# A change to a kernel

A Trainium2 kernel in Tile. Each change is traced through the code before it is run; then its result is given, and at the end why.

## The inputs

From the reference program:

~~~python
D_MODEL = 1024
BATCH = 1
SEQ = 2048
DEPTH = 1
D_MIX = D_MODEL
HEAD_DIM = 64
ATTN_WIDTH = D_MIX // 2
ATTN_HEADS = ATTN_WIDTH // HEAD_DIM
CONV_DIM = D_MIX - ATTN_WIDTH
CONV_GROUPS = 8
CONV_K = 3
D_FF = 2816
BLOCK_Q = 128
EPS = 1e-6
N_MOD = 6
IN_SPLITS = (ATTN_WIDTH, 2 * ATTN_WIDTH, 3 * ATTN_WIDTH, 3 * ATTN_WIDTH + ATTN_HEADS,
             3 * ATTN_WIDTH + ATTN_HEADS + CONV_DIM, 3 * ATTN_WIDTH + ATTN_HEADS + 2 * CONV_DIM)
D_IN = 3 * ATTN_WIDTH + ATTN_HEADS + 3 * CONV_DIM
kernel_name = "hymba_fox_shortconv_convffn_adaln"
_drawn_inputs = setup_inputs
def setup_inputs(seed: int = 0) -> dict:
    key = jax.random.key(seed)
    ks = jax.random.split(key, 16)
    f32 = jnp.float32
    nrm = lambda k, shape, std: jax.random.normal(k, shape, f32) * std
    return {
        "x": nrm(ks[0], (BATCH, SEQ, D_MODEL), 1.0),
        "c": nrm(ks[1], (BATCH, D_MODEL), 1.0),
        "w_ada": nrm(ks[2], (DEPTH, D_MODEL, N_MOD * D_MODEL), 0.5 * D_MODEL ** -0.5),
        "b_ada": nrm(ks[3], (DEPTH, N_MOD * D_MODEL), 0.02),
        "norm1_g": 1.0 + nrm(ks[4], (DEPTH, D_MODEL), 0.02),
        "w_in": nrm(ks[5], (DEPTH, D_MODEL, D_IN), D_MODEL ** -0.5),
        "b_forget": jax.random.uniform(ks[6], (DEPTH, ATTN_HEADS), f32, 1.0, 4.0),
        "q_norm_g": 1.0 + nrm(ks[7], (DEPTH, HEAD_DIM), 0.02),
        "k_norm_g": 1.0 + nrm(ks[8], (DEPTH, HEAD_DIM), 0.02),
        "conv_mix_w": nrm(ks[9], (DEPTH, CONV_K, CONV_DIM), CONV_K ** -0.5),
        "w_out": nrm(ks[10], (DEPTH, D_MIX, D_MODEL), D_MIX ** -0.5),
        "norm2_g": 1.0 + nrm(ks[11], (DEPTH, D_MODEL), 0.02),
        "w_up": nrm(ks[12], (DEPTH, D_MODEL, 2 * D_FF), D_MODEL ** -0.5),
        "ffn_conv_w": nrm(ks[13], (DEPTH, CONV_K, 2 * D_FF), CONV_K ** -0.5),
        "w_down": nrm(ks[14], (DEPTH, D_FF, D_MODEL), D_FF ** -0.5),
    }
def setup_inputs(seed=0):
    import zlib
    import numpy as np
    out = dict(_drawn_inputs(seed))
    spreads = {}
    factors = {'norm1_g': 6.038,
     'q_norm_g': 200.0,
     'k_norm_g': 200.0,
     'norm2_g': 63.172,
     'b_forget': 57.136}
    for name, (base, spread) in spreads.items():
        noise = np.random.default_rng([zlib.crc32(name.encode()), seed]).standard_normal(out[name].shape)
        drawn = base * np.exp(spread * noise) if base else spread * noise
        out[name] = __import__('jax').numpy.asarray(drawn.astype(out[name].dtype))
    for name, factor in factors.items():
        out[name] = (out[name] * factor).astype(out[name].dtype)
    return out
~~~

## The kernel

This version passes the check below. Parts that the changes do not touch are left out, as marked.

~~~python
from contextlib import ExitStack
from itertools import chain
import concourse.bass as bass
import concourse.tile as tile
from concourse import mybir
from concourse.masks import make_identity
from concourse._compat import with_exitstack
F32 = mybir.dt.float32
F32R = mybir.dt.float32r
F16 = mybir.dt.float16
BF16 = mybir.dt.bfloat16
I32 = mybir.dt.int32
AF = mybir.ActivationFunctionType
ALU = mybir.AluOpType
AX = mybir.AxisListType
PSUM = bass.MemoryType.PSUM
DRAM = bass.MemoryType.DRAM
P = 128
S = 2048
D = 1024
H = 8
DH = 64
AW = 512
CD = 512
DFF = 2816
# ... lines 26 to 31 stand in the diff
WU = (NT + 1) * P
WB = 9
LEAD = 1
GROUP = 2
MID = 7
HS = 1.0
LINES = 528
NTEMP = 7
@with_exitstack
def kernel_body(
    ctx: ExitStack,
    tc: tile.TileContext,
    x: bass.AP,
    c: bass.AP,
    w_ada: bass.AP,
    b_ada: bass.AP,
    norm1_g: bass.AP,
    w_in: bass.AP,
# ... lines 50 to 57 left out
    w_down: bass.AP,
    out: bass.AP,
):
    nc = tc.nc
    V, A, G, T = nc.vector, nc.scalar, nc.gpsimd, nc.tensor
    x, c, out = x[0], c[0:1], out[0]
    w_ada, b_ada, w_in, w_out, w_up, w_down = w_ada[0], b_ada[0:1], w_in[0], w_out[0], w_up[0], w_down[0]
    b_forget, ffn_conv_w, conv_mix_w = b_forget[0:1], ffn_conv_w[0], conv_mix_w[0]
    const = ctx.enter_context(tc.tile_pool(name="const", bufs=1))
    edge = ctx.enter_context(tc.tile_pool(name="edge", bufs=1, side="right"))
    edge.tile([P, 120], F32, name="edge")
    dram = ctx.enter_context(tc.tile_pool(name="dram", bufs=1, space=DRAM))
    q_hi = dram.tile([P, 4, S], F16, name="q_hi")
    q_lo = dram.tile([P, 4, S], F16, name="q_lo")
    k_hi = dram.tile([P, 4, S], F16, name="k_hi")
    k_lo = dram.tile([P, 4, S], F16, name="k_lo")
    v_sc = dram.tile([S, AW], F32, name="v_sc")
    v16_sc = dram.tile([4, S, 2, P], F16, name="v16_sc")
    nf_sc = dram.tile([H, S], F32, name="nf_sc")
# ... lines 77 to 83 stand in the diff
    V.tensor_copy(ident_b, ident)
    ones = const.tile([P, P], F32, name="ones")
    V.memset(ones, 1.0)
    maskb = const.tile([P, P], BF16, name="maskb")
    V.memset(maskb, 0.0)
    G.affine_select(out=maskb, in_=maskb, pattern=[[-1, P]], compare_op=ALU.is_ge, fill=NEG, base=0, channel_multiplier=1)
    cst = const.tile([P, P], F32, name="cst")
    g2n = const.tile([P, KD], F32, name="g2n")
    fcw = const.tile([P, 132], F32, name="fcw")
    a1 = const.tile([P, KD], F32, name="a1")
    sh1 = const.tile([P, KD], F32, name="sh1")
    a2 = const.tile([P, KD], F32, name="a2")
    sh2 = const.tile([P, KD], F32, name="sh2")
    cact = const.tile([P, KD], F32, name="cact")
    gq = const.tile([P, 2], F32, name="gq")
    qk = cst[:, 96:102]
    rg = cst[:, 104:112]
    gates = const.tile([P, 2 * D], F32, name="gates")
    halo = const.tile([P, 2 * NPAIR, 2], F32, name="halo")
    G.memset(halo, 0.0)
# ... lines 104 to 108 left out
    def rsqrt_steps(pool, v, n, tag):
# ... lines 110 to 112 left out
        yield V.tensor_scalar(b, v.bitcast(I32), 1, None, op0=ALU.logical_shift_right)
        yield V.tensor_scalar(y.bitcast(I32), b, -1.0, 1597463007.0, op0=ALU.mult, op1=ALU.add)
        yield V.tensor_scalar(v, v, -0.5, None, op0=ALU.mult)
        for it in range(3):
            yield V.tensor_tensor(t, y, y, op=ALU.mult)
            yield V.tensor_tensor(t, t, v, op=ALU.mult)
            yield V.scalar_tensor_tensor(v if it == 2 else y, t, 1.5, y, op0=ALU.add, op1=ALU.mult)
    def rsqrt(*args):
        for _ in rsqrt_steps(*args):
            pass
    def pool_copy(dst, src):
        G.tensor_scalar(dst, src, 1.0, 0.0, op0=ALU.mult, op1=ALU.add)
    K = tc.keep_in_program_order
    def mm3(acc, ah, al, bh, bl, first, last, pin=True):
        for a, b, st, sp in ((ah, bh, first, False), (ah, bl, False, False), (al, bh, False, last)):
            ins = T.matmul(acc, lhsT=a, rhs=b, start=st, stop=sp)
            if pin:
                K(ins)
    st = ExitStack()
    end = ctx.enter_context(ExitStack())
    with ExitStack() as ph:
        hap = tc.tile_pool(name="ha", bufs=1, side="right")
        ha = hap.__enter__()
        wpool = ph.enter_context(tc.tile_pool(name="wpool", bufs=8))
        ps_t = ph.enter_context(tc.tile_pool(name="ps_t", bufs=2, space=PSUM))
        ps_m = ph.enter_context(tc.tile_pool(name="ps_m", bufs=6, space=PSUM))
        h_hi = [[None] * 4 for _ in range(KD)]
        h_lo = [[None] * 4 for _ in range(KD)]
        def alloc_h(pool, chunks):
            for k in range(KD):
                for i in chunks:
                    h_hi[k][i] = pool.tile([P, 512], F32R, name=f"hh{k}_{i}")
                    h_lo[k][i] = pool.tile([P, 512], F32R, name=f"hl{k}_{i}")
        alloc_h(ha, (0, 1))
        def w_slice(src, shape):
            raw = wpool.tile(shape, F32, tag="wr", name="wr", bufs=4)
            nc.sync.dma_start(raw, src)
            return w_split(raw, shape)
        def w_split(raw, shape, eng=V):
            hi, lo = [
                wpool.tile([P, LINES], F32R, tag=t, name=t)[:, 0 : AW + H] if shape[1] == AW + H else wpool.tile(shape, F32R, tag=t, name=t)
                for t in ("wh", "wl")
            ]
            A.activation(hi, raw, AF.Copy)
            eng.tensor_tensor(lo, raw, hi.bitcast(F32), op=ALU.subtract)
            return hi, lo
        with ExitStack() as pa:
            ap = pa.enter_context(tc.tile_pool(name="ap", bufs=1, side="right"))
# ... lines 161 to 167 left out
            rows = lambda v: v.rearrange("a (r k) -> (a r) k", k=P)
            nc.sync.dma_start(sm[64:72, :], rows(c))
            nc.sync.dma_start(sm[0:48, :], rows(b_ada))
            nc.sync.dma_start(sm[48:56, :], rows(norm1_g))
            x_t = []
            def load_x(ch):
                for i in range(4 * ch, 4 * ch + 4):
                    x_t.append((wap_pool if ch == 1 else ap).tile([P, D], F32, tag="x", name="x_t", bufs=4))
# ... lines 176 to 178 left out
            T.transpose(pt[:, 0:P], sm, ident)
# ... lines 180 to 182 left out
            A.activation(ce, cc, AF.Exp, scale=-1.0)
            V.tensor_scalar(ce, ce, 1.0, None, op0=ALU.add)
# ... lines 185 to 187 left out
            V.scalar_tensor_tensor(bg, cst[:, KD : 2 * KD], 1.0, cst[:, 48:56], op0=ALU.add, op1=ALU.mult)
            wv = []
            def modulation(j, other=()):
                other = iter(other)
                pmod = ps_t.tile([P, 512], F32, tag="tr", name="pmod")
                wa = wap_pool.tile([P, KD, 2 * P], F32, tag="wa", name="wa")
                for s in range(2):
                    nc.sync.dma_start(
                        wa[:, :, s * P : (s + 1) * P],
                        w_ada[:, s * D + j * P : s * D + (j + 1) * P].rearrange("(k p) n -> p k n", p=P),
                    )
                raw = wap_pool.tile([P, LINES], F32, tag="wvr", name="wvr", bufs=4)[:, 0 : AW + H]
                nc.sync.dma_start(raw, w_in[j * P : (j + 1) * P, 2 * AW : 3 * AW + H])
                acc = [wap_pool.tile([P, 2 * P], F32, tag=f"mo{e}", name="acc", bufs=2) for e in range(2)]
                for k in range(KD):
                    a = acc[k % 2]
                    if k < 2:
                        K(V.tensor_scalar(a, wa[:, k, :], cact[:, k : k + 1], None, op0=ALU.mult))
                    else:
                        K(V.scalar_tensor_tensor(a, wa[:, k, :], cact[:, k : k + 1], a, op0=ALU.mult, op1=ALU.add))
                    for _ in range(2):
                        for ins in other:
                            K(ins)
                            break
                for ins in other:
                    K(ins)
                for s in range(2):
                    for e in range(2):
                        K(T.matmul(
                            pmod[:, s : s + 1], lhsT=acc[e][:, s * P : (s + 1) * P], rhs=ones[:, 0:1], start=e == 0, stop=e == 1
                        ))
                K(A.activation(sh1[:, j : j + 1], pmod[:, 0:1], AF.Identity, bias=cst[:, j : j + 1]))
                K(A.activation(
# ... lines 221 to 223 left out
                wv.append(w_split(raw, [P, AW + H]))
            def normalize(ch):
                ss = ap.tile([P, 16], F32, tag="ss", name="ss", bufs=2)[:, 0:4]
                for t in range(4):
                    i = ch * 4 + t
                    junk = ap.tile([P, D], BF16, tag="junk", name="junk")
                    K(A.activation(junk, x_t[i], AF.Square, accum_out=ss[:, t : t + 1]))
                yield V.tensor_scalar(ss, ss, 1.0 / D, EPS, op0=ALU.mult, op1=ALU.add)
                yield from rsqrt_steps(ap, ss, 4, "r")
                for t in range(4):
                    i = ch * 4 + t
                    if ch < 1 and t % 2:
                        G.tensor_scalar(x_t[i], x_t[i], ss[:, t : t + 1], 0.0, op0=ALU.mult, op1=ALU.add)
                    else:
                        K(V.tensor_scalar(x_t[i], x_t[i], ss[:, t : t + 1], None, op0=ALU.mult))
            def transpose_in(ch, k):
                pt = ps_t.tile([P, 512], F32, tag="tr", name="pt")
                for t in range(4):
                    K(T.transpose(pt[:, t * P : (t + 1) * P], x_t[ch * 4 + t][:, k * P : (k + 1) * P], ident))
                hf32 = ap.tile([P, 512], F32, tag="hf", name="hf32", bufs=2)
                K(A.activation(hf32, pt, AF.Identity, bias=sh1[:, k : k + 1], scale=a1[:, k : k + 1]))
                if ch:
                    pool_copy(h_hi[k][ch], hf32)
                else:
                    K(A.activation(h_hi[k][ch], hf32, AF.Copy))
                rest = lambda: K(V.tensor_tensor(h_lo[k][ch], hf32, h_hi[k][ch].bitcast(F32), op=ALU.subtract))
# ... lines 250 to 252 left out
            def value_products(pv, ch, t, k):
                ah, al = h_hi[k][ch][:, t * P : (t + 1) * P], h_lo[k][ch][:, t * P : (t + 1) * P]
                for n in range(2):
                    bh, bl = wv[k][0][:, n * 260 : (n + 1) * 260], wv[k][1][:, n * 260 : (n + 1) * 260]
                    mm3(pv[n][:, 0:260], ah, al, bh, bl, k == 0, k == KD - 1)
# ... lines 258 to 260 left out
            early = [[ps_m.tile([P, 512], F32, tag="mm", name="pv") for _ in range(2)] for _ in range(3)]
            for k in range(KD + 2):
# ... lines 263 to 268 left out
                if k == KD - 1:
# ... lines 270 to 272 left out
                    next(norms)
# ... lines 274 to 278 left out
            nc.sync.dma_start(sm3[56:64, :], rows(norm2_g))
            nc.sync.dma_start(sm3[72:84, :], rows(conv_mix_w))
            for i, g in enumerate((q_norm_g, k_norm_g)):
                for j in range(2):
                    nc.sync.dma_start(sm3[84 + i : 85 + i, j * DH : (j + 1) * DH], g)
            fr = rows(ffn_conv_w)
            nc.sync.dma_start(sm2, fr[0:P, :])
            nc.sync.dma_start(sm3[86:90, :], fr[P:132, :])
            for ch in range(4):
# ... lines 288 to 290 left out
                if ch == 2:
                    load_x(3)
                    for g, col in ((0, 2 * D), (1, 5 * D)):
                        nc.sync.dma_start(gates[:, g * D : (g + 1) * D], b_ada[0, col : col + D].partition_broadcast(P))
                for t in range(4):
# ... lines 296 to 300 left out
                    else:
                        pv = [ps_m.tile([P, 512], F32, tag="mm", name="pv") for _ in range(2)]
                        for k in range(KD):
                            value_products(pv, ch, t, k)
                            first = {3: 1, 6: 2, 11: 3}
                            if i in first and k >= 4:
                                transpose_in(first[i], k - 4)
                            elif i - 1 in first and k < 4:
                                transpose_in(first[i - 1], k + 4)
                            elif (i, k) == (4, 4):
# ... lines 311 to 315 left out
                    K(A.activation(vt[:, 0:260], pv[0][:, 0:260], AF.Copy))
# ... lines 317 to 329 left out
        bp = ph.enter_context(tc.tile_pool(name="bp", bufs=2))
# ... lines 331 to 336 left out
        V.tensor_tensor(e_, e_, f2, op=ALU.max)
        A.activation(e_, e_, AF.Exp, scale=-1.0)
        V.tensor_scalar(s_, e_, 2.0, None, op0=ALU.add)
        V.reciprocal(s_, s_)
        V.tensor_tensor(s_, s_, e_, op=ALU.mult)
        V.tensor_tensor(e_, s_, s_, op=ALU.mult)
# ... lines 343 to 345 left out
        V.scalar_tensor_tensor(p_, p_, 1.0, s_, op0=ALU.add, op1=ALU.mult)
        V.tensor_scalar(e_, f2, 0.0, None, op0=ALU.min)
        V.scalar_tensor_tensor(f2, p_, -2.0, e_, op0=ALU.mult, op1=ALU.add)
        tri = bp.tile(n, F32, tag="p_", name="tri", bufs=1)
        G.affine_select(out=tri, in_=ones, pattern=[[1, P]], compare_op=ALU.is_ge, fill=0.0, base=0, channel_multiplier=-1)
# ... lines 351 to 431 left out
        def project(w, col, gain, dst_hi, dst_lo, hooks, lull, following):
# ... lines 433 to 447 left out
            for i in range(NT):
                ch, t = divmod(i, 4)
                acc = ps_m.tile([P, 512], F32, tag="mm", name="acc")
# ... lines 451 to 488 left out
        def modulate(m):
            col, q = ((3, 0), (4, 1), (2, 2), (5, 3))[m // 4][0] * D, m % 4
            acc = bp.tile([P, 256], F32, tag="mo", name="mo", bufs=2)
# ... lines 492 to 512 left out
            def rows():
# ... lines 514 to 569 left out
        def load_head(h):
            pr, r0 = h // 2, (h % 2) * DH
            r1 = r0 + DH
            tiles, steps = [], []
# ... lines 574 to 584 left out
        for j in range(4):
# ... lines 586 to 589 left out
            for ch in range(4):
                if j == 3 and ch == 2:
                    hap.__exit__(None, None, None)
                    sp = st.enter_context(tc.tile_pool(name="sp", bufs=2, side="right"))
                    head, steps = load_head(0)
# ... lines 595 to 597 left out
                for name in ("x", "c", "b"):
                    pr[name] = ps_m.tile([P, 512], F32, tag="mm", name="pr")
                    for k in range(KD):
                        wh, wl = w[name][k // 4]
# ... lines 602 to 630 left out
    fb = end.enter_context(tc.tile_pool(name="fb", bufs=1))
    rim = fb.tile([P, 32], F32, name="rim")
    sums, om, osc, oinv = rim[:, 0:16], rim[:, 16:18], rim[:, 18:20], rim[:, 20:21]
    def raw_tile():
        return fq.tile([P, 1024], F32, tag="raw", name="raw", bufs=4)
    def pair_tiles():
        return (
            fq.tile([P, 1024], F32R, tag="hi", name="hi", bufs=4),
            fq.tile([P, 1024], F32R, tag="lo", name="lo", bufs=4),
# ... lines 640 to 643 left out
    wo, kept, src, wp, mp = {}, {}, {}, {}, {}
    def load_out(n):
        hf, k = n // 8, order[n % 8]
        n0 = hf * 512
        wo[k, hf] = t = fb.tile([P, 512], F32, tag=f"wo{k}{hf}", name="wo")
        K(nc.sync.dma_start(t, w_out[k * P : (k + 1) * P, n0 : n0 + 512]))
        if n == 0:
            wo["junk"] = fb.tile([P, 1024], BF16, tag="src7", name="junk")
# ... lines 652 to 661 left out
        pt = pool.tile([P, 512], F32, tag="x", name="pt")
# ... lines 663 to 666 left out
        pt = pool.tile([P, 512], F32, tag="x", name="pt")
# ... lines 668 to 670 left out
        K(V.tensor_scalar(bits, bits, 0x7F800000, None, op0=ALU.bitwise_and))
        K(V.reciprocal(osc, osc))
        K(V.tensor_scalar(bits, bits, 0x7F800000, None, op0=ALU.bitwise_and))
        K(V.tensor_scalar(osc, osc, 16384.0, None, op0=ALU.mult))
# ... lines 675 to 677 left out
    def load_mixed(Q, i):
        k, cols = order[i], slice(Q * 512, (Q + 1) * 512)
        src[Q, k] = fb.tile([P, 512], F32, tag=f"src{i}", name="src")
        K(nc.sync.dma_start(src[Q, k], m_at[k][:, cols] if k < 4 else m_cv[k - 4][:, cols]))
    def scaled_pair(tile, raw, scale):
        hi, lo = tile[:, 0:512], tile[:, 512:1024]
        K(A.activation(hi, raw, AF.Copy, scale=scale))
        K(V.scalar_tensor_tensor(lo, raw, scale, hi, op0=ALU.mult, op1=ALU.subtract))
        return hi, lo
    def prepare(Q, hf, i):
        k = order[i]
        if Q == 0:
            if i % 2 == 0:
                wp["two"] = fq.tile([P, 2048], F16, tag=("hi", "lo")[hf], name="wp", bufs=4)
            n0 = i % 2 * 1024
            wp[k, hf] = scaled_pair(wp["two"][:, n0 : n0 + 1024], wo[k, hf], osc[:, 1:2])
        if hf == 0:
            mp[Q, k] = scaled_pair(fb.tile([P, 1024], F16, tag=f"wo{k}{Q % 2}", name="mp"), src[Q, k], osc[:, 0:1])
            if Q < 3:
                load_mixed(Q + 1, i)
    def mixed():
        todo = [(Q, hf, i) for Q in range(4) for hf in range(2) for i in range(8)]
        prepare(*todo[0])
        ready = 1
        yield
        for n, (Q, hf, i) in enumerate(todo):
            n0, k = hf * 512, order[i]
            rows = [slice((Q * 4 + t) * P, (Q * 4 + t + 1) * P) for t in range(4)]
            while ready < min(n + (3 if n < 14 else 5), 64):
                prepare(*todo[ready])
                ready += 1
            if hf == 0 and i == 2:
                if Q < 3:
                    kept[Q] = [wide_temp()[:, 0:D] if Q == 1 else raw_tile() for _ in range(4)]
                    for xp, r in zip(kept[Q], rows):
                        K(nc.sync.dma_start(xp, x[r, :]))
            if Q == 3 and i == 2:
                kept[3] = [fb.tile([P, 512], F32, tag=f"src{4 * hf + t}", name="x_q") for t in range(4)]
                for xp, r in zip(kept[3], rows):
                    K(nc.sync.dma_start(xp, x[r, n0 : n0 + 512]))
            if i == 0:
                acc = [ps_d.tile([P, 512], F32, tag="d", name="acc") for _ in range(4)]
            if i != 6:
                for t in range(4):
                    for e in (i,) if i < 7 else (6, 7):
                        a, b = [m[:, t * P : (t + 1) * P] for m in mp[Q, order[e]]]
                        mm3(acc[t], a, b, *wp[order[e], hf], e == 0, e == 7)
            if i == 7:
                for t in range(4):
                    xp = kept[Q][t][:, n0 : n0 + 512] if Q < 3 else kept[Q][t]
                    K(V.scalar_tensor_tensor(xp, acc[t], oinv, xp, op0=ALU.mult, op1=ALU.add))
                    if Q == 3:
                        G.dma_start(x1_sc[Q * 4 + t][:, n0 : n0 + 512], xp)
                    elif hf:
                        G.dma_start(x1_sc[Q * 4 + t], kept[Q][t])
            yield
    with ExitStack() as ph:
        cs = ph.enter_context(tc.tile_pool(name="cs", bufs=6))
        cp = ph.enter_context(tc.tile_pool(name="cp", bufs=2))
        ps_s = st.enter_context(tc.tile_pool(name="ps_s", bufs=4, space=PSUM, side="right"))
# ... lines 738 to 748 left out
        for h in range(H):
            for u in range(NT // 2):
                rows = [], []
                for p, i in enumerate((NT - 1 - u, u)):
                    w = (i + 1) * P
                    for c0 in range(0, w, 512):
                        rows[p].append((h, u, p, i, c0, min(w - c0, 512), c0 + 512 >= w))
                for n in range(4):
                    chunks += [r[n] for r in rows if n < len(r)]
        products = []
        def product(g):
            if len(products) > g:
                return
            while len(products) < min(g + GROUP, len(chunks)):
                h, u, _, i, c0, cw, last = chunks[len(products)]
# ... lines 764 to 766 left out
                K(T.matmul(ps[:, 0:cw], lhsT=qt, rhs=kh[:, c0 : c0 + cw], start=True, stop=False))
                K(T.matmul(ps[:, 0:cw], lhsT=qt, rhs=kl[:, c0 : c0 + cw], start=False, stop=not last))
                if last:
                    K(T.matmul(ps[:, cw - P : cw], lhsT=ident_b, rhs=maskb, start=False, stop=True))
                products.append(ps)
        taken[0] = 0
        def scores(un):
# ... lines 774 to 779 left out
            while taken[0] < len(chunks) and chunks[taken[0]][:2] == (un["h"], un["u"]):
                _, _, p, i, c0, cw, last = chunks[taken[0]]
# ... lines 782 to 787 left out
                K(V.tensor_tensor_reduce(
                    out=s_t[:, o0 + c0 : o0 + c0 + cw], in0=ps[:, 0:cw], in1=nf[:, c0 : c0 + cw], scale=1.0,
                    scalar=-3.0e38 if g == 0 else mx[:, p, g - 1 : g],
                    op0=ALU.add, op1=ALU.max, accum_out=mx[:, p, g : g + 1],
                ))
                if last:
# ... lines 794 to 796 left out
        def weights(un):
            s_t = un["s"]
            nb = cs.tile([P, 2], F32, tag="nb", name="nb")
            K(A.activation(nb, un["mx"], AF.Copy, scale=qk[:, 5:6], bias=LN_PS))
            for p, (_, n, b0) in enumerate(un["parts"]):
                cols = s_t[:, b0 * P : (b0 + n) * P]
                K(A.activation(cols, cols, AF.Exp, bias=nb[:, p : p + 1], scale=qk[:, 4:5], accum_out=un["l"][:, p : p + 1]))
                yield
            un["wide"] = wide = cp.tile([P, 2, WU - WB * P], F16, tag="wide", name="wide", bufs=3)
        def turn(un):
# ... lines 807 to 811 left out
            K(G.tensor_scalar(wide[:, 0, :], s_t[:, WB * P : WU], 1.0, 0.0, op0=ALU.mult, op1=ALU.add))
            K(G.tensor_tensor(wide[:, 1, :], s_t[:, WB * P : WU], wide[:, 0, :], op=ALU.subtract))
            nc.sync.dma_start_transpose(far.rearrange("p a b n -> p (a b) n"), wide.rearrange("p a n -> p (a n)"))
            late = []
            def blocks(b0):
                nb = min(4, WB - b0)
                pt = ps_x.tile([P, 512], F32, tag="x", name="pt")
                for b in range(nb):
                    K(T.transpose(pt[:, b * P : (b + 1) * P], s_t[:, (b0 + b) * P : (b0 + b + 1) * P], ident))
                th, tl = [near[:, a, b0 : b0 + nb, :].rearrange("p b n -> p (b n)") for a in range(2)]
                K(A.activation(th, pt[:, 0 : nb * P], AF.Copy))
                late.append((tl, pt[:, 0 : nb * P], th))
            def rest():
                tl, pt, th = late.pop(0)
                K(V.tensor_tensor(tl, pt, th, op=ALU.subtract))
# ... lines 827 to 839 left out
        def values(un):
            near, far = un["t"]
            h = un["h"]
            rings.append(rings.pop(0))
            po2 = rings[0]
            for p, (i, n, b0) in enumerate(un["parts"]):
                po = po2[:, p, :]
                for b in range(n):
# ... lines 848 to 851 left out
                    K(T.matmul(po, lhsT=t[:, 0, :], rhs=vh, start=b == 0, stop=False))
                    K(T.matmul(po, lhsT=t[:, 0, :], rhs=vl, start=False, stop=False))
                    K(T.matmul(po, lhsT=t[:, 1, :], rhs=vh, start=False, stop=b == n - 1))
# ... lines 855 to 860 left out
        def store(at, pr, chs):
            for ch in chs:
                pt = ps_x.tile([P, 512], F32, tag="x", name="pt")
                for t in range(4):
                    K(T.transpose(pt[:, t * P : (t + 1) * P], at[:, ch * 4 + t, :], ident))
                if pr < 3:
                    tm = fb.tile([P, 512], F32, tag=f"src{ch}", name="tm")
                else:
                    tm = cp.tile([P, 1024], F32, tag="wide", name="tm", bufs=3)[:, 0:512]
                K(A.activation(tm, pt, AF.Copy, scale=vi))
# ... lines 871 to 876 left out
        for s in range(H * nu + 8):
            h, u = divmod(s, nu)
            run = []
            if h < H:
                if u == 0:
                    steps = []
                    if h + 1 < H:
                        heads[h + 1], steps = load_head(h + 1)
                    if h % 2 == 0:
                        if h:
                            v16.append(load_values(h // 2))
                        at = cp.tile([P, NT, P], F32, tag="at", name="at")
                elif h + 1 < H:
                    steps[u - 1]()
                units.append({"h": h, "u": u, "at": at})
            for back, stage in ((1, weights), (0, scores), (2, turn), (4, values)):
                if 0 <= s - back < H * nu:
                    run.append(stage(units[s - back]))
            if s >= 16 and s % 16 in (0, 4):
                slow.append(store(units[s - 5]["at"], (s - 16) // 16, (0, 3) if s % 16 == 0 else (1, 2)))
            if s % 2 == 0 and 28 <= s < 60:
                gated.append(load_out((s - 28) // 2))
            if (H - 1) * nu <= s < H * nu - 1:
                load_mixed(0, s - (H - 1) * nu)
            if s == 61:
                slow.append(out_scales(ps_x))
            if s == H * nu:
                st.close()
                fq = end.enter_context(tc.tile_pool(name="fq", bufs=2, side="right"))
                ps_d = end.enter_context(tc.tile_pool(name="ps_d", bufs=4, space=PSUM, side="right"))
            if s == H * nu:
                mix = mixed()
                next(mix)
            n = 0
            while run or n < 3:
                run = [g for g in run if next(g, 1) is None]
                n += 1
                if n == 3:
                    slow = [g for g in slow if next(g, 1) is None]
            if 28 <= s < 60 and s % 2:
                gated[-1][0]()
            if 30 <= s <= 60 and s % 2 == 0:
                gated[(s - 30) // 2][1]()
            if s == H * nu:
                load_mixed(0, 7)
            if s >= H * nu:
                next(mix)
        for g in slow:
            for _ in g:
                pass
    with ExitStack() as ph:
        fp = ph.enter_context(tc.tile_pool(name="fp", bufs=1))
        ps_u = ph.enter_context(tc.tile_pool(name="ps_u", bufs=3, space=PSUM))
        ps_n = ph.enter_context(tc.tile_pool(name="ps_n", bufs=1, space=PSUM))
        def temp():
# ... lines 932 to 942 stand in the diff
        def low(raw, hi, lo):
            K(V.tensor_tensor(lo, raw, hi, op=ALU.subtract))
        def pair(name, k):
            both = fp.tile([P, 1024], F16, tag=f"{name}{k}", name=name)
            bt[name, k] = both[:, 0:512], both[:, 512:1024]
# ... lines 948 to 955 stand in the diff
            K(A.activation(h, pt, AF.Identity, bias=sh2[:, k : k + 1], scale=a2[:, k : k + 1]))
            return h
        def norm2(Q):
            if Q == 0:
                fp.tile([P, 96], F32, name="rim2")
            ss = fp.tile([P, 16], F32, tag="ss", name="ss", bufs=2)[:, 0:4]
            xn[Q] = kept[Q] if Q < 2 else [wide_temp()[:, 0:D] for _ in range(4)]
            if Q >= 2:
                for t in range(4):
                    K(nc.sync.dma_start(xn[Q][t], x1_sc[Q * 4 + t]))
                yield
            for t in range(4):
                junk = fp.tile([P, D], BF16, tag="t2", name="junk", bufs=NTEMP)
                K(A.activation(junk, xn[Q][t], AF.Square, accum_out=ss[:, t : t + 1]))
                if t % 2:
                    yield
            K(V.tensor_scalar(ss, ss, 1.0 / D, EPS, op0=ALU.mult, op1=ALU.add))
            for ins in rsqrt_steps(fp, ss, 4, "r"):
                K(ins)
# ... lines 975 to 981 stand in the diff
                        h = columns(Q, 4 * n + k)
# ... lines 983 to 994 stand in the diff
                high(b2, b22[0])
                diff(t3, b2, b1)
                diff(b1, b1, b11[0])
                low(b2, *b22)
                yield
                diff(b1, b1, b11[1])
                high(b1, t1s[0])
                high(t3, t3s[0])
                diff(b2, b2, b1)
                low(b1, *t1s)
                low(t3, *t3s)
                high(b2, t2s[0])
                yield
                diff(t4, b21[1], b2)
# ... lines 1009 to 1015 stand in the diff
        add = lambda o, a, b: K(V.tensor_tensor(o, a, b, op=ALU.add))
        sub = lambda o, a, b: K(V.tensor_tensor(o, a, b, op=ALU.subtract))
        used = [0]
        def up_pair():
            n, j = divmod(used[0], 4)
            used[0] += 1
            return [fb.tile([P, 1024], F16, tag=f"wo{order[2 * j + e]}{n % 2}", name="pair") for e in range(2)]
        def up_weights(i):
            raws = [raw_tile() if i else fp.tile([P, 1024], F32, tag="first", name="raw", bufs=2) for _ in range(2)]
            for raw, ct in zip(raws, (i, NPAIR + i)):
                nc.sync.dma_start(
                    raw.rearrange("p (k n) -> p k n", n=P), w_up[:, ct * P : (ct + 1) * P].rearrange("(k p) n -> p k n", p=P)
                )
            (a11, a12), (a21, a22) = [[raw[:, 0:512], raw[:, 512:1024]] for raw in raws]
            pa, pb, pc, pd = [up_pair() for _ in range(4)]
            for raw in raws[::-1]:
                K(A.activation(raw, raw, AF.Copy, scale=rg[:, 1:2]))
            ops = [*halves(pa), *halves(pb), *halves(pc), halves(pd)[0]]
            s1 = temp()
            yield ops
            add(s1, a21, a22)
            sub(a21, a11, a21)
            yield
            high(raws[0], pa[0])
            yield
            low(raws[0], *pa)
            sub(a11, s1, a11)
            sub(a12, a12, a11)
            high(s1, ops[6][0])
            low(s1, *ops[6])
            yield
            high(raws[0], pb[0])
            yield
            low(raws[0], *pb)
            yield
            high(raws[1], pc[0])
            yield
            low(raws[1], *pc)
            yield
        ready = {}
        def first_weights():
            wts = up_weights(0)
            ready["ops"] = next(wts)
            ready["wts"] = wts
# ... lines 1060 to 1070 stand in the diff
            K(A.activation(hi, raw, AF.Copy))
            K(V.tensor_tensor(lo, raw, hi.bitcast(F32), op=ALU.subtract))
            y, wd = halves((hi, lo))
# ... lines 1074 to 1087 stand in the diff
                for k in range(4):
                    c = slice(k * P, (k + 1) * P)
                    bh, bl = bt[name, k]
                    for a, b, st, sp in (
                        (ah[:, c], bh, first and k == 0, False), (ah[:, c], bl, False, False), (al[:, c], bh, False, k == 3)
                    ):
                        K(T.matmul(acc, lhsT=a, rhs=b, start=st, stop=sp, skip_group_check=True))
            def keep_halo(u, ct):
                if hv == 0:
                    K(A.activation(halo[:, ct, :], u[:, 1024:1026], AF.Copy))
            def tap(u, ct):
                y = wide_temp()[:, 0:1024]
                K(A.activation(y, u[:, 0:1024], AF.Copy, scale=fcw[:, ct : ct + 1]))
                return y
            def taps(y, u, ct):
                for m in (1, 2):
                    K(V.scalar_tensor_tensor(y, u[:, m : m + 1024], fcw[:, m * 44 + ct : m * 44 + ct + 1], y, op0=ALU.mult, op1=ALU.add))
            def finish(i, p1, Y, gate, val, yg):
                taps(yg, gate, i)
                add(val[:, 2:514], p1, Y)
                yield
                yv = tap(val, NPAIR + i)
                keep_halo(val, NPAIR + i)
# ... lines 1111 to 1123 stand in the diff
                ]
                next(wts)
                if last:
                    next(last)
                next(wts)
                product(X, o11, "b11", True)
                wts = up_weights(i + 1) if i + 1 < NPAIR else first_pairs(hv)
                ops = next(wts)
                p1 = temp()
# ... lines 1133 to 1138 stand in the diff
                product(Y, os2, "t2", True)
                u2 = temp()
                add(u2, p1, Y)
                next(wts)
                if last:
                    next(last)
                product(X, o12, "b21", False)
                K(A.activation(gate[:, 2:514], X, AF.Copy))
                next(wts)
                next(wts)
                product(Z, os1, "t1", True)
                p5 = temp()
                K(A.activation(p5, Z, AF.Copy))
                product(Y, os3, "t3", False)
                u3 = temp()
                add(u3, p1, Y)
                add(val[:, 514:1026], u3, p5)
                product(Z, os4, "b22", False)
                next(wts)
                add(gate[:, 514:1026], u2, Z)
                yg = tap(gate, i)
                keep_halo(gate, i)
                next(wts)
# ... lines 1162 to 1173 stand in the diff
                        loaded += 1
                    pairs[todo[split]] = split_pair(raws.pop(todo[split]))
                    split += 1
# ... lines 1177 to 1200 stand in the diff
        early = chain(steps[0], (None for _ in range(1)), steps[1], weights)
        for n, _ in enumerate(mix, 8):
            if n >= 17 and n % 8 != 7:
                next(early, None)
        for _ in early:
# ... lines 1206 to 1212 stand in the diff
def kernel(**inputs):
    import numpy as _np
    import concourse.bacc as _bacc
    import concourse.tile as _tile
    from concourse import mybir as _mybir
    from concourse.bass_utils import run_bass_kernel_spmd as _run
    nc = _bacc.Bacc("TRN2", target_bir_lowering=False, num_devices=1)
    arrays, args = {}, []
    for name in _INS:
        a = _np.ascontiguousarray(inputs[name])
        arrays[f"in_{name}_dram"] = a
        args.append(nc.dram_tensor(f"in_{name}_dram", a.shape, _mybir.dt.from_np(a.dtype), kind="ExternalInput").ap())
    for i, (shape, dtype) in enumerate(_OUTS):
        dt = _mybir.dt.from_np(_np.dtype(dtype))
        args.append(nc.dram_tensor(f"out_{i}_dram", shape, dt, kind="ExternalOutput").ap())
    with _tile.TileContext(nc) as tc:
        kernel_body(tc, *args)
    r = _run(nc, [arrays], core_ids=[0])
    return r.results[0]["out_0_dram"]
~~~

## The check

Each version is built for the chip and then run in the instruction-level simulator with its race detector on. The run must end, and the outputs must be finite and agree with the reference within bounds. A version can fail by a data race, a semaphore race, a deadlock, NaN or inf, wrong values, a read of memory that it has not written, or a refusal by the build. The simulator fills memory that was never written with NaN and refuses most reads of bytes that still belong to an earlier tile. Tile gives a tile its slot at its first write; tiles of one tag take their slots in the order in which the code first writes them, while other ready work may be reordered; a deadlock over slots is found when the kernel is built.

## Change 1, to the kernel above

~~~diff
--- before.py
+++ after.py
@@ -26,6 +26,7 @@
 NT = S // P
 KD = D // P
 NPAIR = DFF // P
+NJ = NPAIR // 2
 EPS = 1e-6
 NEG = -1.0e38
 LN_PS = 9.704060527839234
@@ -77,7 +78,8 @@
     m_at = [dram.tile([P, S], F32, name=f"m_at{i}") for i in range(4)]
     m_cv = [dram.tile([P, S], F32, name=f"m_cv{i}") for i in range(4)]
     x1_sc = [dram.tile([P, D], F32, name=f"x1_sc{i}") for i in range(NT)]
-    y_sc = [dram.tile([P, S], F32, name=f"y_sc{i}") for i in range(NPAIR)]
+    y_op = {n: [dram.tile([P, D], F32, name=f"y_{n}_{j}") for j in range(NJ)] for n in ("b11", "b21", "b22", "t1", "t2", "t3", "t4")}
+    w_op = {n: [dram.tile([P, D], F32, name=f"w_{n}_{j}") for j in range(NJ)] for n in ("a11s3", "a12a22", "s1s2", "s4")}
     ident = const.tile([P, P], F32, name="ident")
     make_identity(nc, ident)
     ident_b = const.tile([P, P], BF16, name="ident_b")
@@ -932,11 +934,6 @@
             return fp.tile([P, 512], F32, tag="t2", name="t2", bufs=NTEMP)
         def wide_temp():
             return fp.tile([P, 1040], F32, tag="w4", name="w4", bufs=5)[:, 0:1026]
-        def add_gated(acc, gate, src, dst):
-            g = temp()
-            K(V.tensor_tensor(g, acc, gate, op=ALU.mult))
-            K(V.tensor_tensor(src, src, g, op=ALU.add))
-            nc.sync.dma_start(dst, src)
         bt = {}
         def high(raw, hi):
             K(A.activation(hi, raw, AF.Copy))
@@ -948,8 +945,9 @@
             return bt[name, k]
         diff = lambda o, a, b: K(V.tensor_tensor(o, a, b, op=ALU.subtract))
         xn = {}
+        spare = {"bank": lambda: ps_n.tile([P, 512], F32, tag="n", name="pt")}
         def columns(Q, k):
-            pt = ps_n.tile([P, 512], F32, tag="n", name="pt")
+            pt = spare["bank"]()
             for t in range(4):
                 K(T.transpose(pt[:, t * P : (t + 1) * P], xn[Q][t][:, k * P : (k + 1) * P], ident))
             h = temp()
@@ -975,7 +973,7 @@
             for t in range(4):
                 K(V.tensor_scalar(xn[Q][t], xn[Q][t], ss[:, t : t + 1], None, op0=ALU.mult))
                 if t % 2:
-                    yield
+                    yield "bank" if t == 3 else None
             for k in range(4):
                 if Q % 2 == 0:
                     for n, name in enumerate(("b11", "b21")):
@@ -983,12 +981,12 @@
                         hi, lo = pair(name, k)
                         high(h, hi)
                         low(h, hi, lo)
-                        yield
+                        yield None if (k, n) == (3, 1) else "bank"
                     continue
                 b1 = columns(Q, k)
                 if k:
                     low(t4, *t4s)
-                yield
+                yield "bank"
                 b2, t3, t4 = columns(Q, 4 + k), temp(), temp()
                 b22, t1s, t2s, t3s, t4s = [pair(name, k) for name in ("b22", "t1", "t2", "t3", "t4")]
                 b11, b21 = bt["b11", k], bt["b21", k]
@@ -1009,7 +1007,7 @@
                 low(b2, *t2s)
                 K(V.tensor_tensor(t4, t4, b21[0], op=ALU.add))
                 high(t4, t4s[0])
-                yield
+                yield "bank" if k < 3 else None
             if Q % 2:
                 low(t4, *t4s)
                 yield
@@ -1060,11 +1058,17 @@
             for _ in range(5):
                 next(wts)
                 yield
-        def load_pair(n, i):
-            Q, hf = divmod(n, 2)
+        plan = (("a11", "b11"), ("s2", "t2"), ("a12", "b21"), ("s3", "t3"), ("s1", "t1"), ("a22", "t4"), ("s4", "b22"))
+        place = {
+            "a11": ("a11s3", 0), "s3": ("a11s3", 1), "a12": ("a12a22", 0), "a22": ("a12a22", 1), "s1": ("s1s2", 0), "s2": ("s1s2", 1),
+            "s4": ("s4", 0),
+        }
+        def load_pair(hv, p, j):
+            w, y = plan[p]
+            n, e = place[w]
             raw = raw_tile()
-            K(nc.sync.dma_start(raw[:, 0:512], y_sc[i][:, Q * 512 : (Q + 1) * 512]))
-            K(nc.sync.dma_start(raw[:, 512:1024], w_down[i * P : (i + 1) * P, hf * 512 : (hf + 1) * 512]))
+            K(nc.sync.dma_start(raw[:, 0:512], y_op[y][j][:, hv * 512 : (hv + 1) * 512]))
+            K(nc.sync.dma_start(raw[:, 512:1024], w_op[n][j][:, e * 512 : (e + 1) * 512]))
             return raw
         def split_pair(raw):
             hi, lo = pair_tiles()
@@ -1074,14 +1078,64 @@
             return (*y, *wd)
         raws, pairs = {}, {}
         def first_pairs(hv):
-            for i in range(3):
-                raws[4 * hv, i] = load_pair(4 * hv, i)
-            yield
-            for i in range(3):
-                pairs[4 * hv, i] = split_pair(raws.pop((4 * hv, i)))
+            for j in range(3):
+                raws[hv, 0, j] = load_pair(hv, 0, j)
+            yield
+            for j in range(3):
+                pairs[hv, 0, j] = split_pair(raws.pop((hv, 0, j)))
                 yield
             while True:
                 yield
+        stores = []
+        def store_later(dst, src):
+            stores.append(lambda: K(nc.sync.dma_start(dst, src)))
+        def flush():
+            while stores:
+                stores.pop(0)()
+        def gadd(o, a, b):
+            K(G.tensor_tensor(o, a, b, op=ALU.add))
+        def gsub(o, a, b):
+            K(G.tensor_tensor(o, a, b, op=ALU.subtract))
+        sums = {}
+        def down_inputs(i, hv, y):
+            j = i // 2
+            cols = slice(hv * 512, (hv + 1) * 512)
+            a, b = y[:, 0:512], y[:, 512:1024]
+            if i % 2 == 0:
+                t12 = fq.tile([P, 1024], F32, tag="lo", name="t12", bufs=4)
+                K(nc.sync.dma_start(y_op["b11"][j][:, cols], a))
+                gsub(t12[:, 0:512], b, a)
+                store_later(y_op["t1"][j][:, cols], t12[:, 0:512])
+                sums["t12"], sums["b"] = t12, b
+                return
+            t12, b12 = sums["t12"], sums["b"]
+            t34 = fq.tile([P, 1024], F32, tag="lo", name="t34", bufs=4)
+            K(nc.sync.dma_start(y_op["b21"][j][:, cols], a))
+            K(nc.sync.dma_start(y_op["b22"][j][:, cols], b))
+            gsub(t12[:, 512:1024], b, t12[:, 0:512])
+            gsub(t34[:, 0:512], b, b12)
+            gsub(t34[:, 512:1024], a, t12[:, 512:1024])
+            store_later(y_op["t2"][j][:, cols], t12[:, 512:1024])
+            store_later(y_op["t3"][j][:, cols], t34[:, 0:512])
+            store_later(y_op["t4"][j][:, cols], t34[:, 512:1024])
+        def down_weights(j):
+            wa, wb = [fp.tile([P, 1024], F32, tag="first", name="wd", bufs=2) for _ in range(2)]
+            for e, w in enumerate((wa, wb)):
+                K(nc.sync.dma_start(w, w_down[(2 * j + e) * P : (2 * j + e + 1) * P, :]))
+            yield
+            wc, wd = [fq.tile([P, 1024], F32, tag="lo", name="wd", bufs=4) for _ in range(2)]
+            a11, a21, a12, a22 = wa[:, 0:512], wa[:, 512:1024], wb[:, 0:512], wb[:, 512:1024]
+            s1, s2, s4 = wc[:, 0:512], wc[:, 512:1024], wd[:, 0:512]
+            for w in (wa, wb):
+                K(G.tensor_tensor(w, w, gates[:, D : 2 * D], op=ALU.mult))
+            gadd(s1, a21, a22)
+            gsub(a21, a11, a21)
+            gsub(s2, s1, a11)
+            gsub(s4, a12, s2)
+            for n, w in (("a11s3", wa), ("a12a22", wb), ("s1s2", wc)):
+                store_later(w_op[n][j], w)
+            store_later(w_op["s4"][j][:, 0:512], s4)
+            yield
         def up(hv):
             def product(acc, pair, name, first):
                 ah, al = pair
@@ -1111,13 +1165,17 @@
                 K(A.activation(yg, yg, AF.Silu))
                 taps(yv, val, NPAIR + i)
                 yield
-                K(V.tensor_tensor(yv, yg, yv, op=ALU.mult))
-                nc.sync.dma_start(y_sc[i][:, hv * 1024 : (hv + 1) * 1024], yv)
+                y = fq.tile([P, 1024], F32, tag="hi", name="y", bufs=4)
+                K(V.tensor_tensor(y, yg, yv, op=ALU.mult))
+                down_inputs(i, hv, y)
                 yield
             wts, ops = ready.pop("wts"), ready.pop("ops")
             last = None
             for i in range(NPAIR):
                 o11, o12, os2, os4, os3, o22, os1 = ops
+                flush()
+                if hv == 0 and i % 2:
+                    next(wsum)
                 X, Y, Z = [
                     (ps_u.tile([P, 512], F32, tag="u", name="acc") if i % 2 else ps_d.tile([P, 512], F32, tag="d", name="acc"))
                     for _ in range(3)
@@ -1133,6 +1191,9 @@
                 K(A.activation(p1, X, AF.Copy))
                 if last:
                     next(last)
+                if hv == 0 and i % 2 == 0:
+                    wsum = down_weights(i // 2)
+                    next(wsum)
                 gate, val = wide_temp(), wide_temp()
                 for u, ct in ((gate, i), (val, NPAIR + i)):
                     K(A.activation(u[:, 0:2], halo[:, ct, :], AF.Copy))
@@ -1162,12 +1223,44 @@
                 product(Y, o22, "t4", False)
                 last = finish(i, p1, Y, gate, val, yg)
             return last
-        def down(hv, side):
-            todo = [(n, i) for n in range(4 * hv, 4 * hv + 4) for i in range(NPAIR)]
+        def down(hv, side, other):
+            todo = [(hv, p, j) for p in range(7) for j in range(NJ)]
             loaded = split = 3
-            for e, (n, i) in enumerate(todo):
-                Q, n0 = n // 2, n % 2 * 512
-                rows = [slice((Q * 4 + t) * P, (Q * 4 + t + 1) * P) for t in range(4)]
+            rows = [[slice((Q * 4 + t) * P, (Q * 4 + t + 1) * P) for t in range(4)] for Q in (2 * hv, 2 * hv + 1)]
+            u2, u3 = [[fb.tile([P, 512], F32, tag=f"src{4 * n + t}", name="u") for t in range(4)] for n in range(2)]
+            bank = {
+                "d": lambda: ps_d.tile([P, 512], F32, tag="d", name="pt"),
+                "n": lambda: ps_n.tile([P, 512], F32, tag="n", name="pt"),
+            }
+            xs = {}
+            def x1_tiles(c, n):
+                xs[c, n] = [fb.tile([P, 512], F32, tag=f"wo{4 * (c ^ n) + t}1", name="xs") for t in range(4)]
+                for xp, r in zip(xs[c, n], rows[c]):
+                    K(nc.sync.dma_start(xp, x1_sc[r.start // P][:, n * 512 : (n + 1) * 512]))
+            def write(c, n, t, src):
+                K(nc.sync.dma_start(out[rows[c][t], n * 512 : (n + 1) * 512], src))
+            def evict(p, t):
+                a = acc[t]
+                if p == 0:
+                    K(A.activation(u2[t], a, AF.Copy))
+                elif p == 1:
+                    add(u2[t], u2[t], a)
+                elif p == 2:
+                    add(xs[0, 0][t], xs[0, 0][t], a)
+                    write(0, 0, t, xs[0, 0][t])
+                elif p == 3:
+                    add(u3[t], u2[t], a)
+                    gadd(u3[t], u3[t], xs[1, 1][t])
+                elif p == 4:
+                    add(u3[t], u3[t], a)
+                    write(1, 1, t, u3[t])
+                else:
+                    c, n = ((0, 1), (1, 0))[p - 5]
+                    add(xs[c, n][t], xs[c, n][t], a)
+                    write(c, n, t, xs[c, n][t])
+            extra = {(2, 2): (0, 0), (2, 6): (1, 1), (4, 3): (0, 1), (5, 2): (1, 0)}
+            sets, need = {}, None
+            for e, (_, p, j) in enumerate(todo):
                 while split < min(e + 3, len(todo)):
                     if loaded == split:
                         raws[todo[loaded]] = load_pair(*todo[loaded])
@@ -1177,24 +1270,41 @@
                 while loaded < min(e + 6, len(todo)):
                     raws[todo[loaded]] = load_pair(*todo[loaded])
                     loaded += 1
-                if i == 0:
-                    acc = [ps_d.tile([P, 512], F32, tag="d", name="acc") for _ in range(4)]
-                if i == NPAIR - 3:
-                    xs = [fb.tile([P, 512], F32, tag=f"src{n % 2 * 4 + t}", name="xs") for t in range(4)]
-                    for xp, r in zip(xs, rows):
-                        K(nc.sync.dma_start(xp, x1_sc[r.start // P][:, n0 : n0 + 512]))
-                if i != NPAIR - 2:
+                if (p, j) == (0, 4):
+                    flush()
+                if (p, j) in extra:
+                    x1_tiles(*extra[p, j])
+                if j == 6 and p in (4, 5):
+                    c, n = ((0, 1), (1, 0))[p - 4]
+                    for t in range(4):
+                        gadd(xs[c, n][t], xs[c, n][t], u2[t])
+                if j == 0:
+                    if p in (0, 4):
+                        sets["a"] = [ps_d.tile([P, 512], F32, tag="d", name="acc") for _ in range(4)]
+                    elif p in (1, 3):
+                        sets["b"] = [ps_u.tile([P, 512], F32, tag="u", name="acc") for _ in range(3)] + [bank["n"]()]
+                    acc = sets["b" if p in (1, 3, 5) else "a"]
+                if j != NJ - 2:
                     for t in range(4):
                         c = slice(t * P, (t + 1) * P)
-                        for j in (i,) if i < NPAIR - 1 else (i - 1, i):
-                            yh, yl, wh, wl = pairs[n, j]
-                            mm3(acc[t], yh[:, c], yl[:, c], wh, wl, j == 0, j == NPAIR - 1)
-                if e < 3 or e % 2 == 0:
-                    next(side, None)
-                if i == NPAIR - 1:
-                    for t in range(4):
-                        add_gated(acc[t], gates[:, D + n0 : D + n0 + 512], xs[t], out[rows[t], n0 : n0 + 512])
-            for _ in side:
+                        for jj in (j,) if j < NJ - 1 else (j - 1, j):
+                            yh, yl, wh, wl = pairs[hv, p, jj]
+                            for a, b, st, sp in (
+                                (yh, wh, jj == 0 and p in (0, 1, 3, 4), False), (yh, wl, False, False), (yl, wh, False, jj == NJ - 1)
+                            ):
+                                K(T.matmul(acc[t], lhsT=a[:, c], rhs=b, start=st, stop=sp, skip_group_check=True))
+                        if j == NJ - 1:
+                            evict(p, t)
+                window = p in (0, 2, 3, 6) and (p == 0 or j >= 2)
+                spare["bank"] = bank["d" if p == 3 else "n"]
+                for _ in range(2 if p == 2 and j >= 4 else 1):
+                    if need != "bank" or window:
+                        need = next(side, "end")
+                        if need == "end":
+                            next(other, None)
+                    else:
+                        next(other, None)
+            for _ in chain(side, other):
                 pass
         steps = {Q: norm2(Q) for Q in range(4)}
         weights = first_weights()
@@ -1206,7 +1316,7 @@
             pass
         for hv in range(2):
             last = up(hv)
-            down(hv, last if hv else chain(last, steps[2], steps[3], first_weights()))
+            down(hv, *((last, iter(())) if hv else (chain(last, steps[2], steps[3]), first_weights())))
 _INS = ["x", "c", "w_ada", "b_ada", "norm1_g", "w_in", "b_forget", "q_norm_g", "k_norm_g", "conv_mix_w", "w_out",
         "norm2_g", "w_up", "ffn_conv_w", "w_down"]
 _OUTS = [((1, 2048, 1024), "float32")]
~~~

### Trace

1. The hunks, in order.
   - `NJ` = 22 // 2 = 11.
   - DRAM `y_sc` goes; `y_op` (7 names × 11) and `w_op` (4 × 11) arrive.
   - `add_gated` goes. `columns` takes its PSUM tile from `spare["bank"]`.
   - The yields of `norm2` now say "bank" before a segment that calls `columns`.
   - `load_pair` and `first_pairs` use `(hv, p, j)`.
   - New: `store_later`/`flush`, `down_inputs` (fq tags "hi", "lo"), `down_weights` (fp "first", fq "lo").
   - `finish` puts y in "hi". `up` calls `flush` and `wsum`.
   - `down` runs seven products on ps_d ×4 and ps_u ×3 + ps_n ×1, with fb tags `src*` and `wo*1`.
   - The driver passes `side` and `other`.

2. Is the algebra right? With a[n,e] for w_down and b[e,c] for y: t1 = b12−b11, t2 = b22−t1, t3 = b22−b12. The line `gsub(t34[:, 512:1024], a, t12[:, 512:1024])` gives b21−t2, the negated T4. Weights: s1 = a21+a22, s3 = a11−a21 in place of a21, s2 = s1−a11, s4 = a12−s2. `s1` is read from a21 before a21 is overwritten. Outputs: P1+P2 at (0,0); u2+P7+P5 at (1,1); u2+P7+P4 at (0,1), with P4 added onto P7 in set b; u2+P5+P3 at (1,0). These match Winograd's form, with the gate folded into `w`.

3. Do the accumulation flags hold? start is set at jj == 0 for p in (0,1,3,4). p = 2 and 6 continue set a, and p = 5 continues set b. Every tile owns a whole bank, so no other group's first matmul clears its bits. The Trainium skill's PSUM page says such a clear covers bank × quadrants, and that a synchronised read in the middle of a group is allowed. Closed.

4. Can `columns` need ps_n while set b holds it? Set b lives through p = 1 and p = 3..5. The window is p in (0,2,3,6), and p = 3 switches to ps_d, where set a is finished after p = 2. Each segment containing `columns` follows a yield of "bank": t == 3, each (k, n) except (3,1), `yield "bank"` after b1, and k < 3 at the end. After the loop the bank is "n", and set b was last read at p = 5. Closed.

5. Are the new operands legal? GpSimd instructions touch only SBUF: `gadd(u3, u3, xs)`, `gadd(xs, xs, u2)`, and the y and w tiles. The PSUM reads are on A and V. Each V add has one PSUM input. Closed.

6. Is DRAM written before it is read? Weight stores for j = 10 are queued by `next(wsum)` at i = 21 and emitted by the `flush()` at (p, j) = (0, 4). Load index 10 comes when 10 < e+6, so at e = 5, after the flush. `down_inputs(21)` runs in the third segment of `finish`, at e = 2. The t2 loads start at index 11, e = 6. The order is right for values.

7. Tag "lo" in fq has 4 slots, and from `up(0)` on its tiles are now t12, t34, wc, wd and the low half from `pair_tiles`. In steady state, odd i = 2j+1 does flush, then wc and wd, then t12 from `down_inputs(2j)`. Even i flushes wc, wd and t1, then writes t34. The next odd i flushes t12 and t34 before a new wc. At most four are live: wc, wd, t12, t34. The steady loop closes.

8. What about i = 21, hv = 0? Its opening `flush()` emits the stores of t12 and t34 for j = 9. Then `next(wsum)` writes wc10 and wd10, whose stores stay queued. `wts` becomes `first_pairs(0)`, whose first `next` loads raw 0, 1, 2. After `add(u2, p1, Y)`, `next(wts)` runs `split_pair` 0: lo tile L0. `next(last)` then runs `down_inputs(20)`: t12. After `product(X, o12, "b21", False)` two `next(wts)` run splits 1 and 2: L1 and L2. First writes on the tag are wc10, wd10, L0, t12, L1, L2. Four are held when L1 wants a slot. Which can be released first?

9. wc10 and wd10: their only stores are emitted by the flush at (0, 4), pinned on sync by K. Ahead of them on that queue are the pinned loads from `load_pair` at e = 0..4, indices 3 to 9. Tag "raw" has 4 slots: indices 0–3 fill them, 4 takes raw 0's, and 5 (still e = 0) needs raw 1 or a later one released. raw 1 is read by split 1's subtract, which writes L1. raw 2 is read by L2's subtract, pinned behind L1 on V. raw 3 is read by split 3, later still. So these stores wait for L1.

10. t12: its first store is in the same late flush, and its second half is written at e = 2. It waits for L1 by the same route.

11. L0: its last readers are the matmuls of `down` at e = 0, pinned on T behind all products of i = 21. Among those, `product(Y, o22, "t4", False)` writes Y again, and that must follow the V read `add(u3, p1, Y)`. That add is K'd and comes after the splits, so on V it stands behind the subtract that writes L1. Hence L1 → matmul of `down` → product o22 → add u3 → L1. This route is closed too.

12. Could the scheduler bring a store forward or let L1 go first? K fixes the order on sync, V and T, and the first writes of one tag follow code order. wc10 comes at the head of i = 21, ahead of L1, and both halves of wc and the first half of wd are really written by `gadd`/`gsub`, so each takes a slot. No other `flush()` lies between the head of i = 21 and (0, 4).

13. In hv = 1 no wc/wd exist. The sequence L0, t12, L1, L2 fits four slots, index 3 takes L0's after e = 0, and t34 takes L2's after the e = 2 matmuls. The flush at e = 4 is reachable. Only the hv = 0 handover is stuck.

14. Weighing: algebra, PSUM windows, operand legality and DRAM order close. The "lo" ring at the last iteration of `up(0)` holds wc10, wd10, L0 and t12, and every release lies behind L1's own write. This follows from program order on every schedule, so the build should find a cycle over slots before any value is computed.

Verdict before the run: it deadlocks (chance of passing: 7 in 100).

### Result

The version deadlocked.

~~~text
DeadlockException: Deadlock detected!
Tile raw_18723 (needed by I-18725, InstDMACopy from kernel.py::1024) is waiting for a slot of tag 'first' of pool 'fp' (bufs=2); all of that tag's slots are held by wd_18118, wd_18119.
Tile lo_18317 (needed by I-18319, InstTensorTensor from kernel.py::1076) is waiting for a slot of tag 'lo' (without tag= or offset=, a tile's tag is its name) of pool 'fq' (bufs=4); all of that tag's slots are held by lo_18295, t12_18300, wd_18231, wd_18232.
Tile raw_18395 (needed by I-18396, InstDMACopy from kernel.py::1070) is waiting for a slot of tag 'raw' (without tag= or offset=, a tile's tag is its name) of pool 'fq' (bufs=4); all of that tag's slots are held by raw_18262, raw_18265, raw_18389, raw_18392.
If the tiles on a line above must be live at the same time, raise bufs= for their tag or give some of them another tag.
  line 1338, in kernel: with _tile.TileContext(nc) as tc:
~~~

## Trying a fix

Steps 8 to 11: `lo_18317` is L1; `wd_18231`, `wd_18232`, `lo_18295`, `t12_18300` hold "lo". The last weight stores need an earlier `flush()`. Likewise `4 * (c ^ n) + t` makes loads at (2, 6) and (5, 2) wait for tiles whose `write` follows on sync; `4 * n + t` separates them.

~~~diff
--- before.py
+++ after.py
@@ -1177,4 +1177,6 @@
                 if hv == 0 and i % 2:
                     next(wsum)
+                    if i == NPAIR - 1:
+                        flush()
                 X, Y, Z = [
                     (ps_u.tile([P, 512], F32, tag="u", name="acc") if i % 2 else ps_d.tile([P, 512], F32, tag="d", name="acc"))
@@ -1235,5 +1237,5 @@
             xs = {}
             def x1_tiles(c, n):
-                xs[c, n] = [fb.tile([P, 512], F32, tag=f"wo{4 * (c ^ n) + t}1", name="xs") for t in range(4)]
+                xs[c, n] = [fb.tile([P, 512], F32, tag=f"wo{4 * n + t}1", name="xs") for t in range(4)]
                 for xp, r in zip(xs[c, n], rows[c]):
                     K(nc.sync.dma_start(xp, x1_sc[r.start // P][:, n * 512 : (n + 1) * 512]))
~~~

The stores now precede the handover loads, so L1 and L2 take the slots of wc10 and wd10, and both "first" tiles are freed. With `4 * n + t`, (0, 1) follows (1, 1), whose last read is at p = 3, and (1, 0) follows (0, 0), written out at p = 2. No tile is added. What remains is a slot cycle or wrong value in the never-simulated `down`, so passing is likelier than not. Chance of passing: 74 in 100.

The patched version passed the check.

The pass confirms that no slot cycle, race or wrong value is left in the simulated run; the patched version was not run on a chip. It cures both waits, and no run tested either hunk alone, so the need for the tag hunk rests on the code. On sync, the first loads of `first_pairs(0)` now stand behind the j = 10 weight stores, which wait for GpSimd.

## Why change 1 failed

A tile's slot comes back only after its last use, so a queued store holds the slot until `flush()` emits it. An order pinned with `K` cannot be turned round to help. Before the change the only `lo` tiles written from `up(0)` on were the pairs of `down`, and their matmuls freed them.

The same holds for a tag with one slot: a pinned load into it must not stand, on the same queue, ahead of the pinned store that ends the old tile. Before the change the `xs` tags alternated with `n % 2`, and each group's `dma_start` to `out` came before the next group's load.

On a chip. The build stops while the instructions are being ordered, so no program exists and nothing reaches a chip.

The trace in hindsight. The verdict was right. Steps 8 to 11 decided it: the order wc, wd, L0, t12, L1 and the stop on `raw` hold.

Step 13 is false where it says "Only the hv = 0 handover is stuck." `x1_tiles` is stuck in either half, since `c ^ n` is 0 for both (0, 0) and (1, 1): the load comes at (2, 6), the release at p = 2, j = 10. The pair (0, 1) and (1, 0) repeats this at (5, 2), against a release at p = 5, j = 10. No step tested the `wo` tags. The deadlock of `lo` came first, so no run showed this one, and the patched version separates the tags by `n`. The trace names the `first` tag only in step 1 and did not follow its tiles, whose stores sit in the same list.

To carry over. When stores are queued for a later flush on a pinned queue, check, above all at each phase handover, that nothing the flushed stores must wait for, directly or through another engine, needs a slot those stores must free. Do the same for each reused single-slot tag: where both are pinned on one queue, the new tile's load must come after the old tile's last use.
